# A change to a kernel

A Trainium2 kernel in raw Bass. Each change is traced through the code before it is run; then its result is given, and at the end why.

## The inputs

From the reference program:

~~~python
D_MODEL = 1024
BATCH = 1
SEQ = 512
DEPTH = 2
DEC_BATCH = 8
DEC_SEQ = 16
PAST_LEN = 1024
CHUNK = 64
N_HEADS = 16
HEAD_DIM = D_MODEL // N_HEADS
SB_BLOCK = 128
POOL_WINDOWS = (2, 4, 8, 16)
N_POOL_GROUPS = len(POOL_WINDOWS)
POOL_GROUP = D_MODEL // N_POOL_GROUPS
POOL_MAX = max(POOL_WINDOWS)
D_FF = ((8 * D_MODEL // 3 + 255) // 256) * 256
PLE_DIM = 256
N_POOL = (DEPTH + 1) // 2
N_SB = DEPTH // 2
ALPHA = (2.0 * DEPTH) ** 0.25
BETA = (8.0 * DEPTH) ** -0.25
LN_EPS = 1e-5
SB_SCALE = 1.0 / math.sqrt(HEAD_DIM)
kernel_name = "streaming_pool_stickbreak_hybrid"
_drawn_inputs = setup_inputs
def setup_inputs(seed: int = 0) -> dict:
    key = jax.random.key(seed)
    ks = jax.random.split(key, 20)
    nrm = jax.random.normal
    f32 = jnp.float32
    return {
        "x_prompt": nrm(ks[0], (BATCH, SEQ, D_MODEL), f32),
        "x_sample": nrm(ks[1], (DEC_BATCH, DEC_SEQ, D_MODEL), f32),
        "cache_k": nrm(ks[2], (N_SB, DEC_BATCH, PAST_LEN, N_HEADS, HEAD_DIM), f32),
        "cache_v": nrm(ks[3], (N_SB, DEC_BATCH, PAST_LEN, N_HEADS, HEAD_DIM), f32),
        "state_pool": nrm(ks[4], (N_POOL, DEC_BATCH, POOL_MAX - 1, D_MODEL), f32),
        "p_prompt": nrm(ks[5], (DEPTH, BATCH, SEQ, PLE_DIM), f32),
        "p_sample": nrm(ks[6], (DEPTH, DEC_BATCH, DEC_SEQ, PLE_DIM), f32),
        "ln_g": 1.0 + 0.02 * nrm(ks[7], (DEPTH, 4, D_MODEL), f32),
        "ln_b": 0.02 * nrm(ks[8], (DEPTH, 4, D_MODEL), f32),
        "ffn_w1": nrm(ks[9], (DEPTH, 2, D_MODEL, D_FF), f32) * D_MODEL ** -0.5,
        "ffn_w3": nrm(ks[10], (DEPTH, 2, D_MODEL, D_FF), f32) * D_MODEL ** -0.5,
        "ffn_w2": nrm(ks[11], (DEPTH, 2, D_FF, D_MODEL), f32) * (D_FF ** -0.5 * BETA),
        "pool_w": nrm(ks[12], (N_POOL, N_POOL_GROUPS, POOL_GROUP, POOL_GROUP), f32) * (POOL_GROUP ** -0.5 * BETA),
        "pool_scale": 1.0 + 0.02 * nrm(ks[13], (N_POOL, D_MODEL), f32),
        "sb_w_in": nrm(ks[14], (N_SB, D_MODEL, 3 * D_MODEL), f32) * D_MODEL ** -0.5,
        "sb_w_out": nrm(ks[15], (N_SB, D_MODEL, D_MODEL), f32) * (D_MODEL ** -0.5 * BETA),
        "ple_w_gate": nrm(ks[16], (DEPTH, D_MODEL, D_MODEL), f32) * D_MODEL ** -0.5,
        "ple_b_gate": 0.02 * nrm(ks[17], (DEPTH, D_MODEL), f32),
        "ple_w_proj": nrm(ks[18], (DEPTH, PLE_DIM, D_MODEL), f32) * (PLE_DIM ** -0.5 * BETA),
    }
def setup_inputs(seed=0):
    import zlib
    import numpy as np
    out = dict(_drawn_inputs(seed))
    spreads = {}
    factors = {'pool_scale': 23.673, 'ple_b_gate': 27.28}
    for name, (base, spread) in spreads.items():
        noise = np.random.default_rng([zlib.crc32(name.encode()), seed]).standard_normal(out[name].shape)
        drawn = base * np.exp(spread * noise) if base else spread * noise
        out[name] = __import__('jax').numpy.asarray(drawn.astype(out[name].dtype))
    for name, factor in factors.items():
        out[name] = (out[name] * factor).astype(out[name].dtype)
    return out
~~~

## The kernel

This version passes the check below. Parts that the changes do not touch are left out, as marked.

~~~python
from collections import namedtuple
from contextlib import ExitStack
import concourse.bass as bass
from concourse import mybir
P = 128
D_MODEL = 1024
SEQ = 512
DEPTH = 2
DEC_BATCH = 8
DEC_SEQ = 16
PAST = 1024
HEADS = 16
# ... lines 13 to 15 left out
D_FF = 2816
# ... lines 17 to 21 left out
TOKENS = SEQ + DEC_BATCH * DEC_SEQ
TILES = TOKENS // P
PROMPT_TILES = SEQ // P
DC = D_MODEL // P
FC = D_FF // P
# ... lines 27 to 33 left out
HT = TOKENS // 2
HC = DC // 2
HK = HC * P
QT = P // 2
ORDER = (4, 0, 1, 2, 3)
CUT = 3 * P
PART = (slice(0, CUT), slice(CUT, TOKENS))
RING = 7
RAWS = 3
DH = D_MODEL // 2
SLOT = {name: n for n, name in enumerate("abcdefg")}
ROUNDS = ((0, 2), (2, 4), (6, 4), (10, 4), (14, 4), (18, 4))
# ... lines 46 to 52 left out
UNITS = [("p", 0, 0), ("p", 1, 0), ("s", 0), ("p", 0, 1), ("p", 1, 1), ("s", 1), ("p", 0, 2), ("p", 1, 2), ("s", 2),
# ... lines 54 to 74 left out
OF_NEXT = ("qA", "qB", "kA", "kB", "kt4", "kt1")
# ... lines 76 to 78 left out
def events_of(i, u):
    out = []
    for event in STEP_EVENTS.get(u, []):
        ahead = event[0] in OF_NEXT or u == 9
# ... lines 83 to 86 left out
def number_events():
# ... lines 88 to 92 left out
    table = {}
    for k, key in enumerate(order):
# ... lines 95 to 100 stand in the diff
INPUT_PIECES = (("p0", 6), ("p1", 4))
class Stage:
    def __init__(self, kind, layer, n=0, ln=None, then="none", halves=True):
        self.kind, self.layer, self.n = kind, layer, n
        self.ln, self.then, self.halves = ln, then, halves
        self.y0 = self.gate0 = self.norm0 = self.free0 = self.u0 = self.q0 = self.f = 0
        self.piece = {}
        self.item = {}
        self.prev = self.next = None
# ... lines 110 to 133 left out
        for name, bank in names:
# ... lines 135 to 138 left out
    for st, before in zip(stages, [None] + stages[:-1]):
        st.y0, st.gate0, st.norm0, st.free0 = y, gate, norm, free
        st.prev = before
# ... lines 142 to 147 left out
        if st.kind in ("out", "embed"):
# ... lines 149 to 164 left out
def count_lows(stages):
    count = {True: 0, False: 0}
# ... lines 167 to 173 stand in the diff
def plan_items(stages):
    items = []
    loads = []
    def add(st, kind, at, slot, load=None, col=0, cols=D_MODEL):
        st.item[kind, at] = len(items)
        items.append(Item(kind, st, at, SLOT[slot], col, cols, load))
    for st in stages:
        st.u0 = len(items)
        if st.kind == "ffn":
# ... lines 183 to 186 left out
            def first_diffs(q):
                add(st, "B", q, "cacc"[q] if q < 4 else "dc"[q % 2])
# ... lines 189 to 235 left out
def streaming_trunk(nc, x_prompt, x_sample, cache_k, cache_v, state_pool, p_prompt, p_sample, ln_g, ln_b, ffn_w1,
# ... lines 237 to 249 left out
    with ExitStack() as ctx:
# ... lines 251 to 257 left out
        neg_ident = sb("neg_ident", [P, P], F32R)
# ... lines 259 to 272 left out
        at = {k: ctx.enter_context(nc.sbuf_tensor("region_" + k, [P, n // 4], F32)) for k, n in sizes.items()}
# ... lines 274 to 283 left out
        xt_hi = place("xt", "xt_hi", [P, DC, TOKENS], F32R)
        xt_lo = place("xt", "xt_lo", [P, DC, TOKENS], F32R)
        ring = place("ring", "ring", [P, RING, 2, D_MODEL], F32R)
        raw = place("raw", "raw", [P, RAWS, D_MODEL])
        s_ops = place("work", "s_ops", [P, 3, 2, HC, HT], F32R, start=0)
# ... lines 289 to 312 left out
        e_act = place("work", "e_act", [P, 2, DH])
# ... lines 314 to 338 left out
        ps = ctx.enter_context(nc.psum_tensor("ps", [P, 8, 512], F32))
        const_step = sem("const_step")
        const_r = sem("const_r")
        x_loaded = [sem(f"x_loaded{t}") for t in range(TILES)]
# ... lines 343 to 369 left out
        quarter_copied = sem("quarter_copied")
        quarter_sums = sem("quarter_sums")
        quarter_hi = sem("quarter_hi")
        quarter_lo = sem("quarter_lo")
        o4_hi_done = sem("o4_hi_done")
        o4_lo_done = sem("o4_lo_done")
        sums_a = sem("sums_a")
        sums_b = sem("sums_b")
        diff_a = sem("diff_a")
        diff_b = sem("diff_b")
        acc_full = sem("acc_full")
# ... lines 381 to 384 left out
        e_sig = sem("e_sig")
        e_prod = sem("e_prod")
# ... lines 387 to 390 left out
        x_norm = sem("x_norm")
        piece_full = sem("piece_full")
        piece_hi = sem("piece_hi")
        piece_lo = sem("piece_lo")
        piece_sub = sem("piece_sub")
        piece_lo_act = sem("piece_lo_act")
# ... lines 397 to 470 left out
        for n, (kind, st, at) in enumerate(loads):
# ... lines 472 to 496 left out
        for st in stages:
# ... lines 498 to 572 left out
        def pair_columns(b):
            return slice(QT + P * b, QT + P * (b + 1))
        low_at = count_lows(stages)
        def lowered(k):
            by_act, n = low_at[k]
            return (piece_lo_act if by_act else piece_lo), n
        def right_block(k):
            return sums_right[:, k, :]
        def pair_diff(b):
            return sums_right[:, 2 * b:2 * b + 2, :].rearrange("p k n -> p (k n)")
# ... lines 583 to 638 left out
            def mm(out, w, xx, start=False):
                return pe.matmul(out, w, xx, start=start, stop=True, skip_group_check=True)
# ... lines 641 to 922 left out
        def _(pool):
# ... lines 924 to 928 left out
            def load_gb(st):
                for dst, src in zip(gains(st), (ln_g, ln_b)):
                    row = src[st.layer, st.ln:st.ln + 1, :]
                    pool.dma_start(dst[:, :], row.broadcast_to([P, D_MODEL])).then_inc(rows_loaded(st)[0], 16)
# ... lines 933 to 937 left out
            def diffs(st, q):
                n = st.q0 + q
                pool.wait_ge(t13_done, n + 1)
                pool.tensor_tensor(t_buf[:, 1, :], raw_of(("up", st, q))[:, HK:], t_buf[:, 0, :],
                                   ALU.subtract).then_inc(t24_done, 1)
                pool.wait_ge(t24_done, 2 * n + 1)
                pool.tensor_tensor(t_buf[:, 3, :], raw_of(("gate", st, q))[:, HK:], t_buf[:, 1, :],
                                   ALU.subtract).then_inc(t24_done, 1)
            def quarter_of(st):
# ... lines 947 to 954 left out
                for k in range(3):
                    if st.kind == "load" and k == 1:
                        diffs(st.next, 0)
                    pool.wait_ge(quarter_hi, 3 * f + k + 1)
# ... lines 959 to 972 stand in the diff
                steps = [0]
# ... lines 974 to 1028 left out
                                    pattern=[[-DEC_SEQ, DEC_BATCH], [0, DEC_SEQ]], channel_multiplier=1))
            for st in stages:
# ... lines 1031 to 1042 stand in the diff
                        pool.wait_ge(w_split, st.item["D", FC - 1] + 1)
                        load_p(st.layer)
                if st.kind == "pool":
                    window = st.prev
                    pool.wait_ge(x_norm, window.norm0 + ORDER.index(PROMPT_TILES) + 1)
# ... lines 1048 to 1050 left out
                    pool.wait_ge(acc_full, st.y0)
                    load_gb(st)
                    pool.wait_ge(x_norm, window.norm0 + ORDER.index(PROMPT_TILES - 1) + 1)
# ... lines 1054 to 1060 stand in the diff
                                   ).then_inc(bias_loaded, 16)
                    pool.wait_ge(x_norm, st.norm0)
                    load_gb(st)
# ... lines 1064 to 1070 stand in the diff
                    pool.memset(q_blk1[:], 0.0).then_inc(q_blk_zero, 1)
                    for n in range(2 * TILES):
                        dh, j = divmod(n, TILES)
                        t = ORDER[j]
# ... lines 1075 to 1119 left out
        def _(se):
# ... lines 1121 to 1135 left out
            def deviation(st, j):
                t = ORDER[j]
                se.wait_ge(stat_done, st.norm0 + j + 1)
                se.activation(std[:, t:t + 1], mv[:, t, 1:2], ACT.Sqrt, bias=eps).then_inc(std_done, 1)
# ... lines 1140 to 1142 left out
            def hi(st, j):
                if st.then == "none":
                    return
                k, bank, _ = st.piece[f"x{j}"]
                t = ORDER[j]
                se.wait_ge(piece_full, k)
                if st.then == "blocks" and j == 0 and st.kind != "load":
                    copy_quarters(st)
                se.activation(piece_operand(st, t, 0), piece_source(st, bank, t), ACT.Copy).then_inc(piece_hi, 1)
            def low(st, j):
                if st.then == "none":
                    return
                k, bank, _ = st.piece[f"x{j}"]
                by_act, n = low_at[k]
                if by_act:
                    se.wait_ge(piece_sub, n)
                    se.activation(piece_operand(st, ORDER[j], 1), piece_source(st, bank, ORDER[j]),
                                  ACT.Copy).then_inc(piece_lo_act, 1)
            def quarter_rounded(st):
                f = st.next.f
                se.wait_ge(*lowered(st.piece["x0"][0]))
                for k in range(3):
                    se.wait_ge(quarter_sums, 4 * f + (1, 3, 4)[k])
                    se.activation(quarter_operand(k, 0), quarter_parts(k), ACT.Copy).then_inc(quarter_hi, 1)
            def hi_sums12(st, b):
                k, bank, _ = st.piece["S12" + "ab"[b]]
                se.wait_ge(piece_full, k)
                cols = pair_columns(b)
                se.activation(xt_hi[:, 0:HC, HT + cols.start:HT + cols.stop],
# ... lines 1172 to 1177 stand in the diff
                se.activation(s_ops[:, 1:3, 0, :, pair_columns(0)],
                              ps[:, bank:bank + 2, :].rearrange("p j (c t) -> p j c t", t=P),
                              ACT.Copy).then_inc(piece_hi, 1)
            def hi_right43(st, name):
                k, bank, _ = st.piece[name]
                n = ("S3b", "S4b").index(name)
                se.wait_ge(piece_full, k)
                se.activation(s_ops[:, 1 + n, 0, :, pair_columns(1)],
                              ps[:, bank + n, :].rearrange("p (c t) -> p c t", t=P), ACT.Copy).then_inc(piece_hi, 1)
            def hi_x22(st):
                k, bank, _ = st.piece["X22"]
# ... lines 1189 to 1192 left out
            def p_hi_of(st, c):
                k, bank, _ = st.piece[f"p{c}"]
# ... lines 1195 to 1197 left out
            def first_product(st, q):
                n = st.q0 + q
                se.wait_ge(p1_full, n + 1)
                se.wait_ge(g1_done, n)
                se.activation(c1, ps[:, up_bank(q), 0:HT], ACT.Copy).then_inc(c1_done, 1)
            def silu_of_first(st, q):
                n = st.q0 + q
                se.wait_ge(g1_done, n + 1)
                se.activation(gate_half(q, 0), gate_half(q, 0), ACT.Silu).then_inc(silu1_done, 1)
            def fifth_product(st, q):
                n = st.q0 + q
                se.wait_ge(p5_full, n + 1)
                se.wait_ge(up2_done, n)
                se.activation(c5, ps[:, UP_BANK, 0:HT], ACT.Copy).then_inc(c5_done, 1)
# ... lines 1212 to 1221 left out
            def hidden_hi(st, q):
# ... lines 1223 to 1231 left out
                se.activation(prompt, of_prompt, ACT.Copy).then_inc(h_hi_done, 1)
            def block_products(st):
                prev = st.prev
                unit = st.item
                if prev.kind == "load":
                    first_product(st, 0)
                    hi_sums12(prev, 0)
                    cvt_to(unit["B", 0] + 1)
                    hi_left43(prev)
                    silu_of_first(st, 0)
# ... lines 1242 to 1263 stand in the diff
                cvt_to(unit["C", 1] + 1)
                fifth_product(st, 1)
                cvt_to(unit["B", 2] + 1)
# ... lines 1267 to 1451 left out
            for st in stages:
                prev = st.prev
                if st.kind == "load":
# ... lines 1455 to 1459 left out
                    se.wait_ge(*lowered(st.piece["x0"][0]))
                    copy_quarters(st)
                    quarter_rounded(st)
                    cvt_to(2)
                if st.kind == "ffn":
# ... lines 1465 to 1474 stand in the diff
                    deviation(st, 2)
                    hi(st, 1)
                    deviation(st, 3)
                    low(st, 1)
# ... lines 1479 to 1502 left out
                if st.kind == "embed":
                    def sigmoid(n):
                        se.wait_ge(e_bias, st.gate0 + n + 1)
                        se.activation(e_act[:, n % 2, :], e_act[:, n % 2, :], ACT.Sigmoid).then_inc(e_sig, 1)
# ... lines 1507 to 1524 left out
                    for t in range(TILES):
                        if t in (2, 3):
                            hi(st, t - 2)
                        if t == 3:
# ... lines 1529 to 1538 stand in the diff
                            cvt_to(st.next.item["C", 0] + 1)
                if st.kind == "pool":
                    unit = st.next.item
                    low(prev, 2)
# ... lines 1543 to 1547 left out
                    deviation(st, 1)
                    low(prev, 4)
                    hi(st, 0)
                    low(st, 0)
# ... lines 1552 to 1560 stand in the diff
                    deviation(st, 4)
                if st.kind == "v":
                    low(prev, 2)
                    for n in range(2 * TILES):
                        dh, j = divmod(n, TILES)
                        se.wait_ge(v_full, n + 1)
                        se.activation(v_tok[:, 4 * dh:4 * dh + 4, ORDER[j], :],
                                      ps[:, n % 4, :].rearrange("p (c f) -> p c f", f=P), ACT.Copy).then_inc(v_done, 1)
# ... lines 1569 to 1582 left out
        def _(ve):
# ... lines 1584 to 1588 left out
            done = [0]
            def cvt_to(limit):
                while done[0] < min(limit, n_items):
                    u = done[0]
                    kind, st, at, slot, col, cols, key = items[u]
# ... lines 1594 to 1601 left out
            def first_diffs(st, q):
# ... lines 1603 to 1606 left out
                if st.q0 + q:
                    ve.wait_ge(w_split, (max(st.item["B", q - 1], st.item["D", q - 1]) if q else last_item_before(st, "D")) + 1)
# ... lines 1609 to 1611 left out
            def statistics(t, dh):
                return ve.bn_stats(stats[:, t, 6 * dh:6 * dh + 6], x[:, t, dh * DH:(dh + 1) * DH])
# ... lines 1614 to 1631 stand in the diff
                    statistics(t, 0)
# ... lines 1633 to 1653 left out
            def centre(st, j):
                t = ORDER[j]
                if j == 0:
                    ve.wait_ge(*rows_loaded(st))
                ve.wait_ge(stat_done, st.norm0 + j + 1)
                ve.scalar_tensor_tensor(x[:, t, :], x[:, t, :], mv[:, t, 0:1], gains(st)[0][:, :],
                                        ALU.subtract, ALU.mult).then_inc(x_centred, 1)
            def rescale(st, j):
                t = ORDER[j]
                ve.wait_ge(std_done, st.norm0 + j + 1)
                link(ve.reciprocal(rstd[:, t:t + 1], std[:, t:t + 1]))
                ve.wait_ge(x_centred, st.norm0 + j + 1)
                ve.scalar_tensor_tensor(x[:, t, :], x[:, t, :], rstd[:, t:t + 1], gains(st)[1][:, :],
                                        ALU.mult, ALU.add).then_inc(x_norm, 1)
# ... lines 1668 to 1676 left out
            def normalise(st, j):
                centre(st, j)
                if st.then == "none" and j == TILES - 1:
                    rescale_last(st, j)
                else:
                    rescale(st, j)
            def low(st, j):
                if st.then == "none":
                    return
                k, bank, _ = st.piece[f"x{j}"]
                t = ORDER[j]
                if low_at[k][0]:
                    return
                ve.wait_ge(piece_hi, k)
                ve.tensor_tensor(piece_operand(st, t, 1), piece_source(st, bank, t),
                                 piece_operand(st, t, 0).bitcast(F32), ALU.subtract).then_inc(piece_lo, 1)
            def low_sums12(st, b):
                k, bank, _ = st.piece["S12" + "ab"[b]]
                cols = pair_columns(b)
                right = slice(HT + cols.start, HT + cols.stop)
                ve.wait_ge(piece_hi, k)
                ve.tensor_tensor(xt_lo[:, 0:HC, right], ps[:, bank, :].rearrange("p (c t) -> p c t", t=P),
                                 xt_hi[:, 0:HC, right].bitcast(F32), ALU.subtract)
                ve.tensor_tensor(s_ops[:, 0, 1, :, cols], ps[:, bank + 1, :].rearrange("p (c t) -> p c t", t=P),
                                 s_ops[:, 0, 0, :, cols].bitcast(F32), ALU.subtract).then_inc(piece_lo, 1)
            def low_right43(st, name):
                k, bank, _ = st.piece[name]
                n = ("S3b", "S4b").index(name)
                cols = pair_columns(1)
                ve.wait_ge(piece_hi, k)
                ve.tensor_tensor(s_ops[:, 1 + n, 1, :, cols], ps[:, bank + n, :].rearrange("p (c t) -> p c t", t=P),
                                 s_ops[:, 1 + n, 0, :, cols].bitcast(F32), ALU.subtract).then_inc(piece_lo, 1)
            def low_left43(st):
                k, bank, _ = st.piece["S43a"]
                cols = pair_columns(0)
                ve.wait_ge(piece_hi, k)
                ve.tensor_tensor(s_ops[:, 1:3, 1, :, cols], ps[:, bank:bank + 2, :].rearrange("p j (c t) -> p j c t", t=P),
                                 s_ops[:, 1:3, 0, :, cols].bitcast(F32), ALU.subtract).then_inc(piece_lo, 1)
            def low_x22(st):
                k, bank, _ = st.piece["X22"]
                lo, hi = (xx[:, HC:DC, HT + QT:TOKENS].rearrange("p c (j t) -> p j c t", t=P) for xx in (xt_lo, xt_hi))
# ... lines 1718 to 1738 stand in the diff
                if n >= 2:
                    ve.wait_ge(h_lo_done, n - 1)
                ve.wait_ge(p2_full, n + 1)
                ve.wait_ge(c1_done, n + 1)
                ve.tensor_tensor(gate_half(q, 0), ps[:, GATE_BANK, 0:HT], c1, ALU.add).then_inc(g1_done, 1)
            def hidden_of_first(st, q):
# ... lines 1745 to 1747 left out
                ve.tensor_tensor(r_sum, ps[:, UP_BANK, 0:HT], r_sum, ALU.add).then_inc(up1_done, 1)
# ... lines 1749 to 1773 left out
            def block_products(st):
                prev = st.prev
                unit = st.item
                if prev.kind == "load":
# ... lines 1778 to 1782 left out
                    gate_of_first(st, 1)
                    cvt_to(unit["D", 0] + 1)
                    first_diffs(st, 1)
                    low_sums12(prev, 1)
# ... lines 1787 to 1813 stand in the diff
                hidden_lo(st, 0)
                gate_of_first(st, 2)
# ... lines 1816 to 2006 left out
            for st in stages:
                prev = st.prev
                if st.kind == "load":
                    low(st, 0)
                    low(st, 1)
# ... lines 2012 to 2018 stand in the diff
                    ahead = 2 if st.next.kind == "pool" else 4
                    first = st.next.u0
                    for j in range(TILES):
# ... lines 2022 to 2028 stand in the diff
                        if j == 3:
                            cvt_to(first + ahead)
                if st.kind == "out":
                    unit = st.next.item
# ... lines 2033 to 2048 left out
                if st.kind == "embed":
                    def add_bias(n):
                        dh = n // TILES
                        if n == 0:
                            ve.wait_ge(bias_loaded, 16 * (st.layer + 1))
                        ve.wait_ge(eg_full, st.gate0 + n + 1)
                        ve.tensor_tensor(e_act[:, n % 2, :], ps[:, 2 * (n % 2), :], gate_bias[:, dh * DH:(dh + 1) * DH],
                                         ALU.add).then_inc(e_bias, 1)
# ... lines 2057 to 2061 left out
                    for c in range(PLE // P):
                        k, bank, _ = st.piece[f"p{c}"]
                        ve.wait_ge(piece_hi, k)
                        ve.tensor_tensor(p_lo[:, c, :], ps[:, bank:bank + 2, :].rearrange("p b n -> p (b n)")[:, 0:TOKENS],
# ... lines 2066 to 2102 stand in the diff
                        t = ORDER[j]
                        if t == PROMPT_TILES - 1:
                            ve.wait_ge(rows_stored, 16)
                        elif t == PROMPT_TILES:
                            ve.wait_ge(pool_stored, 16 * DEC_BATCH)
                        else:
                            ve.wait_ge(piece_full, prev.piece[f"x{j + 1}"][0])
                        bank = 2 - 2 * (j % 2)
                        ve.wait_ge(acc_full, st.y0 + j + 1)
# ... lines 2112 to 2150 left out
        def _(pe):
            def mm(out, w, xx, first, last):
                return pe.matmul(out, w, xx, start=first, stop=last, skip_group_check=True)
# ... lines 2154 to 2217 left out
            def subtract(st, j):
                if st.then == "none":
                    return
                k, bank, _ = st.piece[f"x{j}"]
# ... lines 2222 to 2225 left out
                for b in range(2):
                    rounded = piece_operand(st, t, 0)[:, 4 * b:4 * b + 4]
# ... lines 2228 to 2238 left out
            def turn_sum(bank, first, second):
                for block in (first, second):
                    for c in range(HC if block is not None else 0):
# ... lines 2242 to 2249 stand in the diff
                for xx in (xt_hi, xt_lo):
                    ins = mm(ps[:, bank + 1, :].rearrange("p (c t) -> p c t", t=P), neg_ident[:],
# ... lines 2252 to 2280 stand in the diff
                        pe.wait_ge(x_loaded[t], 16)
                else:
                    pe.wait_ge(x_norm, st.norm0 + TILES)
# ... lines 2284 to 2300 left out
            s2_op, s3_op, s4_op = (tuple(s_ops[:, k, hl] for hl in range(2)) for k in range(3))
            def product1(st, q):
                n, u = st.q0 + q, st.item["A", q]
                if q >= 3:
                    pe.wait_ge(silu2_done, n - 2)
                elif q == 0:
                    pe.wait_ge(*lowered(st.prev.piece["x2"][0]))
                    if st.prev.kind in ("pool", "out"):
                        pe.wait_ge(x_upd, st.y0 - 1)
                elif q == 1 and st.prev.kind == "pool":
                    pe.wait_ge(x_upd, st.y0)
                if q < 2 and st.prev.kind == "embed":
                    pe.wait_ge(e_bias, st.prev.gate0 + 2 * TILES - 1 + q)
                elif q == 2 and st.prev.kind == "embed":
                    pe.wait_ge(e_prod, st.prev.gate0 + 2 * TILES)
                split_of(u)
                block_product(up_bank(q), u, 0, *x11, True).then_inc(p1_full, 1)
            def product2(st, q):
                n, u = st.q0 + q, st.item["A", q]
                if q:
                    pe.wait_ge(g1_done, n)
                elif st.prev.kind == "out":
                    pe.wait_ge(x_upd, st.y0)
                elif st.prev.kind == "embed":
                    pe.wait_ge(e_prod, st.prev.gate0 + 2 * TILES - 1)
                block_product(GATE_BANK, u, HK, *x12, True).then_inc(p2_full, 1)
# ... lines 2327 to 2333 left out
            def product4(st, q):
                n, u = st.q0 + q, st.item["D", q]
                if q == 0:
                    pe.wait_ge(*lowered(st.prev.piece["X22"][0]))
                pe.wait_ge(up2_done, n + 1)
                block_product(up_bank(q), u, HK, *x22, False).then_inc(p4_full, 1)
# ... lines 2340 to 2345 stand in the diff
                pe.wait_ge(up1_done, n)
                block_product(UP_BANK, u, 0, *s1_op, True).then_inc(p5_full, 1)
            def product6(st, q):
                n, u = st.q0 + q, st.item["B", q]
                pe.wait_ge(c1_done, n + 1)
                block_product(up_bank(q), u, HK, *s2_op, False).then_inc(p6_full, 1)
# ... lines 2352 to 2366 left out
            def down_part(st, r, n, c):
                first, chunks = ROUNDS[r]
# ... lines 2369 to 2430 left out
            for st in stages:
# ... lines 2432 to 2435 left out
                if st.kind == "ffn":
# ... lines 2437 to 2440 left out
                    if prev.kind == "load":
# ... lines 2442 to 2446 left out
                        add_sums12(prev, 1)
                        product1(st, 2)
                        add_right43(prev)
# ... lines 2450 to 2460 stand in the diff
                        product2(st, 2)
                        product5(st, 0)
# ... lines 2463 to 2510 left out
                if st.kind == "embed":
# ... lines 2512 to 2568 left out
                    gate(4)
                    projection(3)
# ... lines 2571 to 2576 stand in the diff
                        t = ORDER[j]
                        bank = 2 - 2 * (j % 2)
                        pe.wait_ge(*lowered(prev.piece[f"x{j}"][0]))
                        pe.wait_ge(x_upd, st.y0 + (0, 0, 1, 2, 3)[j])
# ... lines 2581 to 2583 left out
                        if j == 1:
                            pe.wait_ge(silu2_done, prev.q0 + FC)
# ... lines 2586 to 2656 left out
~~~

## The check

Each version is built for the chip and then run in the instruction-level simulator with its race detector on. The run must end, and the outputs must be finite and agree with the reference within bounds. A version can fail by a data race, a semaphore race, a deadlock, NaN or inf, wrong values, a read of memory that it has not written, or a refusal by the build. The simulator fills memory that was never written with NaN and refuses most reads of bytes that still belong to an earlier tile.

## Change 1, to the kernel above

~~~diff
--- before.py
+++ after.py
@@ -95,6 +95,8 @@
         count[event_on_act(key[1])] += 1
         table[key] = (k, count[event_on_act(key[1])])
     return order, table
+LOWS_ON_SCALAR = {"ffn": ("x0", "x1", "x2", "x3", "x4"), "pool": ("x0", "x1", "S12a"), "embed": ("x2", "S12a"),
+                  "out": ("x0", "x1", "x2")}
 BLOCK_PIECES = (("x0", 4), ("x1", 6), ("x2", 4), ("S12a", 6), ("S12b", 4), ("S43a", 6), ("S4b", 6), ("S3b", 6), ("X22", 6))
 LOAD_PIECES = (("x0", 4), ("x1", 6), ("x2", 2), ("S12a", 4), ("S43a", 6), ("S12b", 4), ("S4b", 6), ("S3b", 6), ("X22", 6))
 TILE_PIECES = (("x0", 4), ("x1", 6), ("x2", 4), ("x3", 6), ("x4", 4))
@@ -167,7 +169,7 @@
     table = {}
     for st in stages:
         for name, (k, _, _) in st.piece.items():
-            by_act = st.kind in ("ffn", "pool", "out") and name[0] == "x"
+            by_act = name in LOWS_ON_SCALAR.get(st.kind, ())
             count[by_act] += 1
             table[k] = (by_act, count[by_act])
     return table
@@ -959,14 +961,13 @@
                     pool.tensor_tensor(quarter_operand(k, 1), quarter_parts(k), quarter_operand(k, 0).bitcast(F32),
                                        ALU.subtract).then_inc(quarter_lo, 1)
             def pair_sums(st):
-                f = st.next.f - 1
                 pool.wait_ge(x_norm, st.norm0 + ORDER.index(2) + 1)
-                pool.wait_ge(quarter_lo, 3 * f + 6)
+                pool.wait_ge(quarter_lo, 3 * st.next.f + 3)
                 pool.tensor_tensor(sums_block(0), x[:, 2, 0:HK], x[:, 2, HK:], ALU.add).then_inc(sums_a, 1)
-                pool.wait_ge(sums_a, 4 * f + 1)
+                pool.wait_ge(sums_a, 1)
                 pool.tensor_tensor(sums_block(1), sums_block(0), x[:, 0, 0:HK], ALU.subtract).then_inc(sums_a, 1)
                 pool.tensor_tensor(sums_block(3), x[:, 0, 0:HK], x[:, 2, 0:HK], ALU.subtract).then_inc(sums_a, 1)
-                pool.wait_ge(sums_a, 4 * f + 2)
+                pool.wait_ge(sums_a, 2)
                 pool.tensor_tensor(sums_block(2), x[:, 0, HK:], sums_block(1), ALU.subtract).then_inc(sums_a, 1)
             def build_bands(st):
                 nw = len(WINDOWS)
@@ -1031,12 +1032,12 @@
                 if st.kind == "load":
                     quarter_of(st)
                 if st.kind == "ffn":
-                    diffs(st, 1)
-                    if st.f:
-                        pool.wait_ge(x_norm, st.norm0)
-                    load_gb(st)
-                    for q in range(2, FC):
+                    for q in range(1, FC):
                         diffs(st, q)
+                        if q == 4:
+                            if st.f:
+                                pool.wait_ge(x_norm, st.norm0)
+                            load_gb(st)
                     if st.then == "window":
                         build_bands(st)
                     if st.next.kind == "embed":
@@ -1054,7 +1055,6 @@
                     pool.dma_start(new_pool_prompt[0, 0], x[P - PREV:P, PROMPT_TILES - 1, :]).then_inc(rows_stored, 16)
                     diffs(st.next, 0)
                     quarter_of(st)
-                    pair_sums(st)
                 if st.kind == "embed":
                     pool.wait_ge(acc_full, st.y0)
                     pool.dma_start(gate_bias[:, :], ple_b_gate[st.layer:st.layer + 1, :].broadcast_to([P, D_MODEL])
@@ -1064,7 +1064,6 @@
                     if st.then == "blocks":
                         diffs(st.next, 0)
                         quarter_of(st)
-                        pair_sums(st)
                 if st.kind == "v":
                     pool.wait_ge(acc_full, st.y0)
                     pool.memset(q_blk0[:], 0.0).then_inc(q_blk_zero, 1)
@@ -1172,6 +1171,14 @@
                               ps[:, bank, :].rearrange("p (c t) -> p c t", t=P), ACT.Copy)
                 se.activation(s_ops[:, 0, 0, :, cols], ps[:, bank + 1, :].rearrange("p (c t) -> p c t", t=P),
                               ACT.Copy).then_inc(piece_hi, 1)
+            def low_left12(st):
+                k, bank, _ = st.piece["S12a"]
+                cols = pair_columns(0)
+                se.wait_ge(piece_sub, low_at[k][1])
+                se.activation(xt_lo[:, 0:HC, HT + cols.start:HT + cols.stop],
+                              ps[:, bank, :].rearrange("p (c t) -> p c t", t=P), ACT.Copy)
+                se.activation(s_ops[:, 0, 1, :, cols], ps[:, bank + 1, :].rearrange("p (c t) -> p c t", t=P),
+                              ACT.Copy).then_inc(piece_lo_act, 1)
             def hi_left43(st):
                 k, bank, _ = st.piece["S43a"]
                 se.wait_ge(piece_full, k)
@@ -1242,22 +1249,33 @@
                     first_product(st, 1)
                     cvt_to(unit["D", 0] + 1)
                     hi_sums12(prev, 1)
+                    first_product(st, 2)
+                    silu_of_first(st, 1)
+                    hi_right43(prev, "S4b")
+                    hi_right43(prev, "S3b")
+                    fifth_product(st, 0)
                 else:
                     se.preload_act_table(ACT.Silu)
                     if prev.kind == "out":
                         first_product(st, 0)
-                    cvt_to(unit["B", 0] + 1)
-                    first_product(st, 1)
-                    silu_of_first(st, 0)
-                    hi_sums12(prev, 0)
+                        cvt_to(unit["B", 0] + 1)
+                        first_product(st, 1)
+                        silu_of_first(st, 0)
+                        hi_sums12(prev, 0)
+                    else:
+                        first_product(st, 1)
+                        silu_of_first(st, 0)
+                        hi_sums12(prev, 0)
+                        cvt_to(unit["B", 0] + 1)
+                        low_left12(prev)
                     hi_sums12(prev, 1)
                     hi_left43(prev)
-                first_product(st, 2)
-                silu_of_first(st, 1)
-                hi_right43(prev, "S4b")
-                hi_right43(prev, "S3b")
-                cvt_to(unit["D", 0] + 1)
-                fifth_product(st, 0)
+                    first_product(st, 2)
+                    silu_of_first(st, 1)
+                    cvt_to(unit["D", 0] + 1)
+                    fifth_product(st, 0)
+                    hi_right43(prev, "S4b")
+                    hi_right43(prev, "S3b")
                 common_sum(st, 0)
                 cvt_to(unit["D", 1] + 1)
                 hi_x22(prev)
@@ -1465,10 +1483,16 @@
                     block_products(st)
                     ahead = 2 if st.next.kind == "pool" else 4
                     first = st.next.u0
-                    cvt_to(first + 1)
-                    deviation(st, 0)
-                    cvt_to(first + 2)
-                    deviation(st, 1)
+                    if ahead == 2:
+                        deviation(st, 0)
+                        cvt_to(first + 1)
+                        deviation(st, 1)
+                        cvt_to(first + 2)
+                    else:
+                        cvt_to(first + 1)
+                        deviation(st, 0)
+                        cvt_to(first + 2)
+                        deviation(st, 1)
                     hi(st, 0)
                     cvt_to(first + min(ahead, 3))
                     low(st, 0)
@@ -1529,10 +1553,12 @@
                             if st.then == "blocks":
                                 quarter_rounded(st)
                             hi(st, 2)
+                            low(st, 2)
+                            sigmoid(TILES + 4)
                         if t == 4 and st.then == "blocks":
                             first_product(st.next, 0)
                         deviation(st, t)
-                        if t < TILES - 1:
+                        if t < 3:
                             sigmoid(TILES + t + 1)
                         if t == 3 and st.then == "blocks":
                             cvt_to(st.next.item["A", 2] + 1)
@@ -1552,9 +1578,8 @@
                     deviation(st, 2)
                     hi(st, 1)
                     quarter_rounded(st)
+                    hi(st, 2)
                     low(st, 1)
-                    hi(st, 2)
-                    low(st, 2)
                     cvt_to(unit["A", 2] + 1)
                     deviation(st, 3)
                     first_product(st.next, 0)
@@ -1614,18 +1639,21 @@
             def moments(t, last_stats):
                 link(last_stats)
                 ve.bn_aggr(mv[:, t, :], stats[:, t, :]).then_inc(stat_done, 1)
+            def gated(st, n):
+                e = e_act[:, n % 2, :]
+                ve.wait_ge(acc_full, st.y0 + n + 1)
+                ve.wait_ge(e_sig, st.gate0 + n + 1)
+                ve.tensor_tensor(e, e, ps[:, 2 * (n % 2) + 1, :], ALU.mult).then_inc(e_prod, 1)
             def evacuate(st, n):
                 dh, j = divmod(n, TILES)
                 t = j if st.kind == "out" and dh == 0 else ORDER[j]
                 dst = x[:, t, dh * DH:(dh + 1) * DH]
-                ve.wait_ge(acc_full, st.y0 + n + 1)
                 if st.kind == "embed":
-                    ve.wait_ge(e_sig, st.gate0 + n + 1)
                     e = e_act[:, n % 2, :]
-                    ve.tensor_tensor(e, e, ps[:, 2 * (n % 2) + 1, :], ALU.mult).then_inc(e_prod, 1)
                     ve.wait_ge(e_prod, st.gate0 + n + 1)
                     ve.scalar_tensor_tensor(dst, dst, ALPHA, e, ALU.mult, ALU.add).then_inc(x_upd, 1)
                 else:
+                    ve.wait_ge(acc_full, st.y0 + n + 1)
                     ve.scalar_tensor_tensor(dst, dst, ALPHA, ps[:, n % 4, :], ALU.mult, ALU.add).then_inc(x_upd, 1)
                 ve.wait_ge(x_upd, st.y0 + n + 1)
                 if dh == 0:
@@ -1718,21 +1746,28 @@
                 ve.wait_ge(piece_hi, k)
                 ve.tensor_tensor(lo, ps[:, bank:bank + 2, :].rearrange("p j (c t) -> p j c t", t=P), hi.bitcast(F32),
                                  ALU.subtract).then_inc(piece_lo, 1)
-            def pair_diffs():
-                for t, done in ((0, diff_a), (1, diff_b)):
-                    ve.wait_ge(x_loaded[t], 16)
-                    ve.wait_ge(x_loaded[t + 2], 16)
-                    ve.tensor_tensor(pair_diff(t), x[:, t, :], x[:, t + 2, :], ALU.subtract).then_inc(done, 1)
+            def left_diff(st):
+                if st.kind == "load":
+                    ve.wait_ge(x_loaded[0], 16)
+                    ve.wait_ge(x_loaded[2], 16)
+                else:
+                    ve.wait_ge(x_norm, st.norm0 + ORDER.index(2) + 1)
+                ve.tensor_tensor(pair_diff(0), x[:, 0, :], x[:, 2, :], ALU.subtract).then_inc(diff_a, 1)
+            def right_diff(st):
+                if st.kind == "load":
+                    ve.wait_ge(x_loaded[1], 16)
+                    ve.wait_ge(x_loaded[3], 16)
+                else:
+                    ve.wait_ge(x_norm, st.norm0 + TILES)
+                ve.tensor_tensor(pair_diff(1), x[:, 1, :], x[:, 3, :], ALU.subtract).then_inc(diff_b, 1)
             def pair_sums12(st):
-                f = st.next.f - 1
                 ve.wait_ge(x_norm, st.norm0 + TILES)
                 ve.tensor_tensor(sums_right[:, 0, :], x[:, 3, 0:HK], x[:, 3, HK:], ALU.add).then_inc(sums_b, 1)
-                ve.wait_ge(sums_b, 4 * f + 1)
+                ve.wait_ge(sums_b, 1)
                 ve.tensor_tensor(sums_right[:, 1, :], sums_right[:, 0, :], x[:, 1, 0:HK], ALU.subtract).then_inc(sums_b, 1)
             def pair_sums43(st):
-                f = st.next.f - 1
                 ve.tensor_tensor(sums_right[:, 3, :], x[:, 1, 0:HK], x[:, 3, 0:HK], ALU.subtract).then_inc(sums_b, 1)
-                ve.wait_ge(sums_b, 4 * f + 2)
+                ve.wait_ge(sums_b, 2)
                 ve.tensor_tensor(sums_right[:, 2, :], x[:, 1, HK:], sums_right[:, 1, :], ALU.subtract).then_inc(sums_b, 1)
             def gate_of_first(st, q):
                 n = st.q0 + q
@@ -1787,27 +1822,33 @@
                     low_right43(prev, "S4b")
                     low_right43(prev, "S3b")
                 else:
-                    pair_sums12(prev)
                     if prev.kind == "out":
+                        pair_sums12(prev)
                         gate_of_first(st, 0)
-                    cvt_to(unit["C", 0] + 1)
-                    pair_sums43(prev)
-                    cvt_to(unit["B", 0] + 1)
-                    low_sums12(prev, 0)
-                    gate_of_first(st, 1)
+                        cvt_to(unit["C", 0] + 1)
+                        pair_sums43(prev)
+                        cvt_to(unit["B", 0] + 1)
+                        low_sums12(prev, 0)
+                        gate_of_first(st, 1)
+                    else:
+                        left_diff(prev)
+                        cvt_to(unit["C", 0] + 1)
+                        gate_of_first(st, 1)
+                        cvt_to(unit["B", 0] + 1)
+                        right_diff(prev)
                     low_sums12(prev, 1)
                     low_left43(prev)
+                    cvt_to(unit["D", 0] + 1)
+                    first_diffs(st, 1)
                     low_right43(prev, "S4b")
                     low_right43(prev, "S3b")
-                    cvt_to(unit["D", 0] + 1)
-                    first_diffs(st, 1)
                 hidden_of_first(st, 0)
                 cvt_to(unit["B", 1] + 1)
                 up_of_second(st, 0)
                 cvt_to(unit["D", 1] + 1)
                 low_x22(prev)
+                cvt_to(unit["C", 1] + 1)
                 first_diffs(st, 2)
-                cvt_to(unit["C", 1] + 1)
                 cvt_to(unit["B", 2] + 1)
                 hidden_of_second(st, 0)
                 hidden_of_first(st, 1)
@@ -2012,7 +2053,8 @@
                     cvt_to(1)
                     low(st, 2)
                     first_diffs(st.next, 0)
-                    pair_diffs()
+                    left_diff(st)
+                    right_diff(st)
                     cvt_to(2)
                 if st.kind == "ffn":
                     block_products(st)
@@ -2022,7 +2064,7 @@
                         evacuate_down(st, LAST, 2 * j)
                         evacuate_down(st, LAST, 2 * j + 1)
                         if j < 3:
-                            cvt_to(first + min(ahead, j + 1))
+                            cvt_to(first + min(ahead, j + 1 if ahead > 2 else j))
                         normalise(st, j)
                         if 1 <= j <= 3:
                             low(st, j - 1)
@@ -2066,37 +2108,42 @@
                                          p_hi[:, c, :].bitcast(F32), ALU.subtract).then_inc(piece_lo, 1)
                     cvt_to(st.u0 + RING)
                     for n in range(4):
+                        gated(st, n)
                         evacuate(st, n)
                         if n < 2:
                             add_bias(n + 2)
                     cvt_to(st.u0 + RING + 3)
                     add_bias(4)
+                    gated(st, 4)
                     evacuate(st, 4)
                     cvt_to(st.u0 + st.per_dh + RING)
                     add_bias(TILES)
                     if st.then == "blocks":
                         first_diffs(st.next, 0)
-                    for t in range(TILES):
+                    for t in range(3):
+                        gated(st, TILES + t)
                         evacuate(st, TILES + t)
-                        if t in (2, 3):
-                            low(st, t - 2)
-                        if t < 3:
-                            centre(st, t)
-                            add_bias(TILES + t + 1)
-                            rescale(st, t)
-                        if t == 3:
-                            add_bias(TILES + t + 1)
-                            low(st, 2)
-                            centre(st, t)
+                        if t == 2:
+                            low(st, 0)
+                        centre(st, t)
+                        add_bias(TILES + t + 1)
+                        rescale(st, t)
+                    gated(st, TILES + 3)
+                    low(st, 1)
+                    evacuate(st, TILES + 3)
+                    add_bias(TILES + 4)
+                    gated(st, TILES + 4)
+                    evacuate(st, TILES + 4)
+                    centre(st, 3)
                     if st.then == "blocks":
                         cvt_to(st.next.item["A", 2] + 1)
-                    rescale(st, TILES - 2)
+                    rescale(st, 3)
                     if st.then == "blocks":
-                        centre(st, TILES - 1)
+                        centre(st, 4)
                         gate_of_first(st.next, 0)
-                        rescale(st, TILES - 1)
+                        rescale(st, 4)
                     else:
-                        normalise(st, TILES - 1)
+                        normalise(st, 4)
                 if st.kind == "pool":
                     unit = st.next.item
                     def mix(j):
@@ -2242,8 +2289,11 @@
                         ins = turned(ps[:, bank, c * P:(c + 1) * P], block[:, c * P:(c + 1) * P], block is first and c == 0)
                 return ins
             def add_sums12(st, b):
-                pe.wait_ge(x_loaded[2 + b], 16)
-                pe.wait_ge(quarter_copied, 1)
+                if st.kind == "load":
+                    pe.wait_ge(x_loaded[2 + b], 16)
+                    pe.wait_ge(quarter_copied, 1)
+                else:
+                    pe.wait_ge(x_norm, st.norm0 + ORDER.index(2 + b) + 1)
                 bank = piece_banks(st, "S12" + "ab"[b])
                 turn_sum(bank, x[:, 2 + b, 0:HK], x[:, 2 + b, HK:])
                 turn_sum(bank + 1, x[:, 2 + b, 0:HK], x[:, 2 + b, HK:])
@@ -2252,29 +2302,35 @@
                              xx[:, 0:HC, pair_columns(b)], False, True)
                 ins.then_inc(piece_full, 1)
             def add_left43(st):
-                pe.wait_ge(diff_a, 1)
+                pe.wait_ge(diff_a, st.next.f + 1)
                 bank = piece_banks(st, "S43a")
                 turn_sum(bank, pair_diff(0)[:, 0:HK], None)
                 turn_sum(bank + 1, pair_diff(0)[:, 0:HK], pair_diff(0)[:, HK:]).then_inc(piece_full, 1)
             def add_right43(st):
-                pe.wait_ge(diff_b, 1)
+                pe.wait_ge(diff_b, st.next.f + 1)
                 bank = piece_banks(st, "S4b")
                 turn_sum(bank + 1, pair_diff(1)[:, 0:HK], pair_diff(1)[:, HK:]).then_inc(piece_full, 1)
                 turn_sum(bank, pair_diff(1)[:, 0:HK], None).then_inc(piece_full, 1)
             def turn_sums12(st, b):
-                f = st.next.f - 1
-                pe.wait_ge((sums_a, sums_b)[b], 4 * f + 2)
+                pe.wait_ge((sums_a, sums_b)[b], 2)
                 turn_block(st, "S12" + "ab"[b], *((right_block(k) if b else sums_block(k)) for k in (0, 1)))
             def turn_left43(st):
-                pe.wait_ge(sums_a, 4 * st.next.f)
+                pe.wait_ge(sums_a, 4)
                 turn_block(st, "S43a", sums_block(3), sums_block(2))
             def turn_right43(st):
-                pe.wait_ge(sums_b, 4 * st.next.f)
+                pe.wait_ge(sums_b, 4)
                 bank = piece_banks(st, "S4b")
                 for n, k in ((1, 2), (0, 3)):
                     for c in range(HC):
                         ins = pe.transpose(ps[:, bank + n, c * P:(c + 1) * P], right_block(k)[:, c * P:(c + 1) * P], ident)
                     ins.then_inc(piece_full, 1)
+            def subtract_left12(st):
+                k, bank, _ = st.piece["S12a"]
+                cols = pair_columns(0)
+                pe.wait_ge(piece_hi, k)
+                for n, rounded in enumerate((xt_hi[:, 0:HC, HT + cols.start:HT + cols.stop], s_ops[:, 0, 0, :, cols])):
+                    ins = mm(ps[:, bank + n, :].rearrange("p (c t) -> p c t", t=P), neg_ident[:], rounded, False, True)
+                ins.then_inc(piece_sub, 1)
             def turn_x22(st):
                 if st.kind == "load":
                     for t in (2, 3):
@@ -2340,6 +2396,7 @@
             def product5(st, q):
                 n, u = st.q0 + q, st.item["B", q]
                 if q == 0:
+                    pe.wait_ge(*lowered(st.prev.piece["S12a"][0]))
                     pe.wait_ge(*lowered(st.prev.piece["S12b"][0]))
                     pe.wait_ge(quarter_lo, 3 * st.f + 3)
                 split_of(u)
@@ -2450,11 +2507,24 @@
                         product2(st, 2)
                         product5(st, 0)
                         product6(st, 0)
+                    elif prev.kind != "out":
+                        product1(st, 1)
+                        product2(st, 0)
+                        product1(st, 2)
+                        add_sums12(prev, 0)
+                        product2(st, 1)
+                        subtract_left12(prev)
+                        add_sums12(prev, 1)
+                        add_left43(prev)
+                        product2(st, 2)
+                        product5(st, 0)
+                        add_right43(prev)
+                        product6(st, 0)
                     else:
                         product1(st, 1)
                         product2(st, 0)
+                        turn_sums12(prev, 0)
                         product1(st, 2)
-                        turn_sums12(prev, 0)
                         product2(st, 1)
                         turn_sums12(prev, 1)
                         turn_left43(prev)
@@ -2571,6 +2641,8 @@
                     projection(4)
                     for n in range(5, 2 * TILES):
                         gate(n)
+                        if n == 2 * TILES - 1:
+                            subtract(st, 2)
                         projection(n)
                 if st.kind == "pool":
                     def mix(j):
~~~

### Trace

1. The diff in order.
- `LOWS_ON_SCALAR` replaces the rule by kind: pool keeps x0, x1 on the scalar engine and gains S12a there; embed gets x2 and S12a.
- `count_lows`: numbering for `piece_lo`, `piece_lo_act`, `piece_sub`.
- `pair_sums`, `pair_sums12/43`, `turn_*`: constants on `sums_a`, `sums_b`; the pool-engine calls for pool and embed go.
- `load_gb` moves after q == 4.
- `low_left12`, `subtract_left12`: new work on S12a, banks 6 and 7.
- Scalar, vector and tensor `block_products` reordered; `add_*` used for pool and embed; `left_diff`/`right_diff` write `sums_right`.
- ffn end with `ahead == 2`: deviations and conversions swap.
- Embed: `gated` split from `evacuate`, new `subtract(st, 2)`.
- `product5` waits for S12a.

2. `sums_a` counts. Only the out stage still builds sums by the printed branches. It increments 1, 2, 3, 4; waits are 1, 2 in `pair_sums`, 2 in `turn_sums12`, 4 in `turn_left43`. `sums_b` has the same four. `3 * st.next.f + 3` equals the old `3 * f + 6` with f = next.f - 1. The constants fit a single use.

3. `diff_a`/`diff_b`: load gives 1 (next.f = 0), pool 2 (next.f = 1), embed 3 (next.f = 2). Waits are `st.next.f + 1` = 1, 2, 3. Out comes after these and does not use them. Exact.

4. Does `piece_sub` arrive in table order? For pool the scalar names are x0, x1, S12a; for embed x2, S12a. The tensor engine's x subtracts come in the preceding stage and `subtract_left12` in the next ffn, so the order matches the table. `low_left12` waits `low_at[k][1]`, also the scalar engine's order. How `subtract` treats pool's x2 stands in lines 2222 to 2225, left out, as does the vector engine's pool call of `low(st, 2)`. For pool, the vector `low` returns early only when `low_at[k][0]`, so a call that was formerly empty now does the work.

5. Is x1's low part ready when product1(0) reads `x11`? It waits only `lowered(x2)`, and the pieces are now on different engines.
Pool: the scalar engine issues `hi(st, 2)`, `low(st, 1)`, then `cvt_to(unit["A", 2] + 1)`. `split_of(u)` waits for item A0's split, whose scalar conversion follows `low(st, 1)` unless lines 1543 to 1547 did it earlier. The scalar queue is strict FIFO by the Trainium skill's PSUM page.
Embed: the vector engine issues `low(st, 1)` before `cvt_to(st.next.item["A", 2] + 1)`, while its earlier limit is `st.u0 + st.per_dh + RING`. If `per_dh` is large enough that this stays within the embed items, A0 is split afterwards. The split orders both cases on what is printed; the semaphore for x2 alone would not.

6. `add_sums12(prev, 0)` waits x_norm 3 + 1 = 4, tile 2; b = 1 waits 5, tile 3. It also subtracts `xt_hi`/`xt_lo` columns 64 to 191 (tile 0, piece x1) or 192 to 319 (tile 1, piece x2). Product1(0) stands ahead of it on the tensor engine, so the order of step 5 covers both. S12a reuses bank 6 after x1, S12b bank 4 after x2; `piece_banks` is left out. Dropping `quarter_copied` matters only where S12a follows x0 in bank 4, which is the load list; here x2 took bank 4 in between.

7. `subtract_left12`: waits piece_hi k, after `hi_sums12` has read banks 6 and 7, then adds -hi with start False. The turn opened both banks, so the bits are set and it accumulates. No other start goes into those banks, since S43a follows later. `low_left12` waits piece_sub, then writes `xt_lo` and `s_ops[:, 0, 1]`. `product5` waits for it. Operands have the dtypes of the existing hi copies, legal on both engines.

8. Does the block order hang? Tensor: product1(1), product2(0), product1(2), add S12a, product2(1), subtract, add S12b, left43, product2(2), product5(0), right43, product6(0). Scalar: c1 of 1, silu 0, hi S12a, cvt B0, low S12a, hi S12b, hi S43a, c1 of 2, silu 1, cvt D0, fifth 0, hi S4b, S3b. Vector: left_diff, cvt C0, gate 1, cvt B0, right_diff, low S12b, low S43a, cvt D0, diffs 1, S4b, S3b. Product2(1) needs g1 = 1, made by gate 0 earlier. Product2(2) needs gate 1, which needs c1 = 2 and p2 = 2, both earlier. If vector cvt C0 needs the scalar half, that comes after hi S12a, which needs only product1(2) and the add. Fifth 0 needs product5(0), which needs S12a and S12b lows. The hi order S12a, S12b, S43a, S4b, S3b matches piece_full. No cycle.

9. Embed tail, n = 7, 8, 9. Vector: gated(7), evacuate(7), low 0, centre 2, add_bias(8), rescale 2, gated(8), low 1, evacuate(8), add_bias(9), gated(9). Scalar at t = 3: hi 1, quarters, hi 2, low 2, sigmoid(9), deviation(3). Tensor: gate(9), subtract x2, projection(9). Sigmoid(8) was issued at t = 2, so gated(8) proceeds; low 2 needs the subtract, which needs hi 2; then gated(9) gets its sigmoid and projection. The place of x2's turn is in left-out lines; it must precede the subtract. `e_act[1]` is refilled by add_bias(9) after evacuate(7) consumed it. With `then == "none"` the hi, low and subtract return.

10. Would the swap at an ffn end before pool hang? Vector j = 0 converts nothing and needs only deviation(0), issued first. j = 1 converts first + 1, after deviation(0), then needs deviation(1), issued next. j = 2 converts first + 2. Matched.

11. `left_diff` writes `sums_right` blocks 0 and 1 where `pair_sums12` wrote them, with a wait on norm 4; `right_diff` writes 2 and 3 after all five. Later `load_gb` still waits for the former norm and comes well before this stage's centre, guarded by `rows_loaded`. C1 ahead of first_diffs(2) removes no wait.

12. Forecast: the counts agree and the printed orders close. The riskiest new access is product1(0) reading x1's low part, closed by `split_of(u)` behind `cvt_to(unit["A", 2] + 1)`. Hidden pool-stage calls leave some doubt; a pass is expected.

Verdict before the run: it passes the check (chance of passing: 69 in 100).

### Result

The version failed with a data race.

~~~text
RaceCondition: Single-core race (core 0)
READ(xt_lo_50) without proper synchronization with prior op WRITE(xt_lo_50) which is Activation instruction #310, but this READ is only synchronized with Activation instructions through #309.
Prior Instruction I-2895 : ACT Activation wait:S[piece_sub]>=7 out=[dt.float32r@xt_lo_50_set+64:[[5120, 128], [640, 8], [1, 128]]] in=[dt.float32@ps_set+3072:[[4096, 128], [1, 1024]], 0, 1, 0] func=ActivationFunctionType.Copy  update:S[piece_lo_act]++1
Current Instruction I-15230 :  PE Matmult out=[dt.float32@ps_set:[[4096, 128], [1, 320]]] in=[dt.float32r@xt_lo_50_set:[[5120, 128], [1, 320]], dt.float32r@ring_51_set:[[14336, 128], [1, 128]]] start_tensor_calc=False stop_tensor_calc=False tile_size=(128, 128) tile_position=(0, 0) 
Prior Instruction Traceback:
  File
~~~

## Trying a fix

The tensor engine's `Matmult` reads columns 0 to 319 of `xt_lo`, as `product1` does for `x11`; the activation writes columns 64 to 191 of all eight chunks, out of banks 6 and 7. That is tile 0, piece x1, and `piece_sub` 7 (five ffn pieces, then pool x0, x1) makes it pool's `low(st, 1)`. The traceback is cut. `product1` at q == 0 waits only for x2's low. `LOWS_ON_SCALAR` moved pool's x2 to vector, where it needs only `hi(st, 2)`, now issued before `low(st, 1)`. So x2 no longer covers x1. Step 5's shelter, `split_of(u)`, fails, likely because item A0 was converted earlier. Embed has the same slip mirrored: x1 on vector, x2 on scalar. The reader must await both pieces; waiting there serves both stages and keeps the split.

~~~diff
--- before.py
+++ after.py
@@ -2361,4 +2361,5 @@
                     pe.wait_ge(silu2_done, n - 2)
                 elif q == 0:
+                    pe.wait_ge(*lowered(st.prev.piece["x1"][0]))
                     pe.wait_ge(*lowered(st.prev.piece["x2"][0]))
                     if st.prev.kind in ("pool", "out"):
~~~

In pool the new wait reaches x1 on `piece_lo_act`, which also covers x0; in embed it reaches x1 on `piece_lo`. Load and out keep all three pieces on one engine, so the wait adds nothing there. No count changes. The x1 subtract already preceded `product1` in the passing pool order, so a deadlock is unlikely. The main risk is a later race among the reordered S12a, bank or `sums_right` accesses that this first failure hid. Chance of passing: 77 in 100.

The patched version passed the check.

The run confirms that the patch clears the race and that the new wait causes no deadlock; the patched version was not run on a chip. It cures the fault: the wait orders the read after a write it needs, and gives up no part of the change. For embed, the printed lines show only that the wait for x2 does not cover x1; whether `split_of(u)` covered it rests on left-out lines, and no run tested that stage alone. That x1's subtract already preceded `product1` in pool rests on left-out lines.

## Why change 1 failed

The rule that decides the case comes from the message: a read must be ordered after the write whose bytes it takes. Before the change pool's x0, x1 and x2 were all lowered on the scalar engine and counted on `piece_lo_act`, so waiting for x2's count waited for x1's as well. The Trainium skill's overview says engines run in parallel and synchronise only through semaphores, so a chip could read stale low halves too (not run).

The trace in hindsight. Step 5 went wrong. It asked the right question and saw that x2's semaphore alone would not cover x1, then closed the race with `split_of(u)`. The support was that A0's scalar conversion follows `low(st, 1)`. But `cvt_to(unit["A", 2] + 1)` states only an upper limit and converts whatever remains below it; it does not show that A0 remains. Step 5 named this exception itself and still closed.

The printed order `hi(st, 2)`, `low(st, 1)`, set beside a vector subtraction that waits only for `piece_hi`, was enough to keep the suspicion open.

Step 6 leaned on the same claim for the columns that `add_sums12(prev, 0)` subtracts, so that closure falls as well. In the patched version the new wait stands ahead of it on the tensor queue, given step 6's reading that `product1(0)` comes first.

Step 12 named this very access as the riskiest, yet repeated the unproved closure. For embed, step 5 also guessed `per_dh`; the message concerns the pool case alone.

To carry over. When a change moves one of several pieces to another engine, recheck every wait that named one piece for all of them. A conversion limit such as `cvt_to(n)` shows no order for an item that may already have been converted.
